# A change to a kernel

A Trainium2 kernel in raw Bass. Each change is traced through the code before it is run; then its result is given, and at the end why.

## The inputs

From the reference program:

~~~python
D_MODEL = 1024
BATCH = 1
SEQ = 128
DEPTH = 2
DEC_BATCH = 1
DEC_SEQ = 512
PAST_LEN = 128
GRID_W = 64
ROPE_BASE = 10000.0
NORM_EPS = 1e-6
NEG_INF = -1e30
QBLOCK = 128
N_BRANCH = 4
BRANCH_W = 256
RET_H = 4
RET_DK = 64
RET_DV = 64
RET_CHUNK = 128
WIN_HQ = 4
WIN_HKV = 2
WIN_HD = 64
WINDOW = 128
WIN_BLOCK = 128
DIFF_H = 4
DIFF_D = 32
DIFF_DV = 2 * DIFF_D
MLA_H = 4
MLA_NOPE = 64
MLA_ROPE = 32
MLA_V = 64
MLA_QRANK = 256
MLA_KVRANK = 128
D_FF = 2816
CONV_W = 3
IN_SPLITS = (RET_H * RET_DK, RET_H * RET_DK, RET_H * RET_DV, RET_H * RET_DV, WIN_HQ * WIN_HD, WIN_HKV * WIN_HD, WIN_HKV * WIN_HD, DIFF_H * 2 * DIFF_D, DIFF_H * 2 * DIFF_D, DIFF_H * DIFF_DV, MLA_QRANK, MLA_KVRANK, MLA_ROPE)
IN_WIDTH = sum(IN_SPLITS)
kernel_name = 'hybrid_diffusion_step'
~~~

The reference program's inputs, by name, type and shape:

~~~text
x_prompt: float32 [1, 128, 1024]
x_sample: float32 [1, 512, 1024]
state_ret: float32 [1, 2, 2, 4, 64, 64]
cache_win_k: float32 [1, 2, 128, 2, 64]
cache_win_v: float32 [1, 2, 128, 2, 64]
cache_diff_k: float32 [1, 2, 128, 4, 64]
cache_diff_v: float32 [1, 2, 128, 4, 64]
cache_mla_ckv: float32 [1, 2, 128, 128]
cache_mla_krope: float32 [1, 2, 128, 32]
c: float32 [1, 1024]
c_ctx: float32 [1024]
w_mod: float32 [2, 1024, 6144]
b_mod: float32 [2, 6144]
g_mix: float32 [2, 1024]
w_in: float32 [2, 1024, 2720]
ret_decay: float32 [2, 2, 4]
win_sink: float32 [2, 4]
diff_lambda: float32 [2, 4, 32]
g_diff: float32 [2, 64]
g_mla_q: float32 [2, 256]
w_mla_uq: float32 [2, 256, 384]
g_mla_kv: float32 [2, 128]
w_mla_ukv: float32 [2, 128, 512]
w_branch: float32 [2, 4, 256, 1024]
w_gate: float32 [2, 1024, 4096]
b_gate: float32 [2, 4096]
w_out: float32 [2, 1024, 1024]
g_ffn: float32 [2, 1024]
w_up: float32 [2, 1024, 5632]
b_up: float32 [2, 5632]
w_conv: float32 [2, 3, 5632]
b_conv: float32 [2, 5632]
w_down: float32 [2, 2816, 1024]
g_final: float32 [1024]
~~~

## The kernel

This version passes the check below. Parts that the changes do not touch are left out, as marked.

~~~python
import math
from contextlib import ExitStack
import numpy as np
import concourse.bass as bass
from concourse import mybir
F32 = mybir.dt.float32
F32R = mybir.dt.float32r
ACT = mybir.ActivationFunctionType
ALU = mybir.AluOpType
AX = mybir.AxisListType
P = 128
D = 1024
KD = D // P
# ... lines 14 to 16 left out
TOK = CTX + LAT
T = TOK // P
NL = LAT // P
HALF = TOK // 2
# ... lines 21 to 27 left out
BW = 256
IN_W = 2720
NB = 4
SCALES = {1: 64 ** -0.5, 2: 32 ** -0.5, 3: 96 ** -0.5}
BANK = 512
PADDED = TOK + 2
# ... lines 34 to 40 stand in the diff
AHEAD = 2
def mlp_order():
    items = []
    for g, (j0, nj) in enumerate(UP_GROUPS):
        first = j0 + (AHEAD if g else 0)
        items += [("up", j) for j in range(first, j0 + nj)]
        if g + 1 < len(UP_GROUPS):
            n0 = UP_GROUPS[g + 1][0]
            items += [("up", j) for j in range(n0, n0 + AHEAD)]
# ... lines 50 to 88 left out
MOD_ORDER = [i for p in range(4) for i in (p, p + 4)] + list(range(8, 24))
PAIR_AT = {(g, dh, kh): 4 * g + 2 * dh + kh for g in range(2) for dh in range(2) for kh in range(2)}
def weight_units(li):
    mod = iter(MOD_ORDER[8 if li else 0:])
    win = lambda g: [("in", (g, half), True, li) for half in range(2)]
    mods = lambda n: [("mod", next(mod), False, li) for _ in range(n)]
    gate = lambda n, mp: [("gate", (n, mp), True, li)]
# ... lines 96 to 102 stand in the diff
    units += [("out", (dh, kh), True, li) for dh in range(2) for kh in range(2)]
    for kind, i in MLP:
        units.append((kind, i, True, li))
        if kind == "down" and i in PAIR_AT and li + 1 < DEPTH:
            units.append(("mod", MOD_ORDER[PAIR_AT[i]], False, li + 1))
    return units
ROW_BANK = ((0, 1, 2, 3, 4), (0, 1, 5, 6, 7))
TURN_BANK = {"in": ((2, 3), (1, 4), (3, 5), (6, 7), (4, 5)), "ffn": ((2, 3), (0, 1), (4, 5), (2, 3), (6, 7))}
# ... lines 111 to 114 left out
CUT = 2 * P
PARTS = (slice(0, CUT), slice(CUT, TOK))
WHOLE = ((0, 0, CTX), (1, CTX, TOK))
LAYER_UNITS = [weight_units(li) for li in range(DEPTH)]
UNITS = [unit for layer in LAYER_UNITS for unit in layer]
UNIT_AT = {(li, kind, i): u for u, (kind, i, _, li) in enumerate(UNITS)}
RAW = 3
WS = 2
EARLY_HOME = {("mod", 1): RAW, ("mod", 5): RAW + 1, ("mod", 3): RAW + 2, ("mod", 7): RAW + 3}
def unit_homes():
    homes, ring = [], 0
    for kind, i, _, li in UNITS:
# ... lines 127 to 132 left out
HOME = unit_homes()
SPLIT_KEYS = [(kind, i) for kind, i, split, _ in LAYER_UNITS[0] if split]
assert SPLIT_KEYS == [(kind, i) for kind, i, split, _ in LAYER_UNITS[1] if split]
N_SPLIT = len(SPLIT_KEYS)
HALF_BY_VECTOR = SPLIT_KEYS.index(("gate", (1, 0)))
def part_slots():
    slots, n = [], 0
    for key in SPLIT_KEYS:
        if key == ("up", 0):
# ... lines 142 to 144 left out
            n += 1
    return slots
SLOT = part_slots()
FLIP = (N_SPLIT - 1) % WS
def part_slot(li, s):
    return WS if SLOT[s] == WS else (SLOT[s] + li * FLIP) % WS
# ... lines 151 to 157 stand in the diff
    return next((v for v in range(u - 1, -1, -1) if HOME[v] == HOME[u]), None)
HEADS = [(br, t, h) for br in (1, 2, 3) for t in range(T) for h in range(4)]
PROBS = {1: 4, 2: 6, 3: 4}
MAPS = []
for a, (br, t, h) in enumerate(HEADS):
    MAPS += [(a, c) for c in range(2 if br == 2 else 1)]
FIRST_MAP = [next(m for m, (b, _) in enumerate(MAPS) if b == a) for a in range(len(HEADS))]
N_MAPS, N_HEADS = len(MAPS), len(HEADS)
EARLY = 10
def fill_order(br):
    n, at = br - 1, (8, 14, 18)[br - 1]
    gate = lambda c: ("gate", 16 * n + c)
# ... lines 170 to 179 stand in the diff
    items += [branch(14), branch(15)]
    for k, where in enumerate((5, 13, 21, 29) if br == 2 else (5, 13, 21, 29, 35, 41)):
        items[where:where] = [mod(k), None]
    if br == 2:
        items = items[1:2] + [None] + items[2:]
    steps = [[item for item in items[i:i + 2] if item] for i in range(0, len(items), 2)]
    if br == 2:
        assert steps[18:] == [[branch(13), gate(15)], [branch(14), branch(15)]], steps[18:]
        steps[18:] = [[branch(13)], [branch(14)], [gate(15)], [branch(15)]]
    return steps
FILL = {br: fill_order(br) for br in (1, 2, 3)}
FILLS = [("gate", c) for c in range(EARLY)]
for br in (1, 2, 3):
    FILLS += ([("gate", 16)] if br == 2 else []) + [item for step in FILL[br] for item in step]
FILL_BANK = {("gate", c): 7 for c in list(range(EARLY)) + [16]}
for br in (1, 2, 3):
    for q, item in enumerate(item for step in FILL[br] for item in step):
        FILL_BANK[item] = (7, 5)[(q + (br == 2)) % 2]
def last_use(br, mp):
    return next(i for i, step in enumerate(FILL[br]) if ("gate", 16 * (br - 1) + 4 * mp + 3) in step)
# ... lines 200 to 215 left out
def build(nc, a, outs):
    (y_prompt, y_sample, o_state, o_win_k, o_win_v, o_diff_k, o_diff_v, o_ckv, o_krope) = outs
    where, n_const = const_at()
    ctx = ExitStack()
    with ctx:
# ... lines 221 to 243 left out
        mod = at("mod", [P, 48, 2])
# ... lines 245 to 264 left out
        BASE = (top[0] + 511) // 512 * 512
# ... lines 266 to 268 left out
        z5 = at("z5", [P, T, 160], offset=FM + 12288)
# ... lines 270 to 310 left out
        sig = at("sig", [P, 2, TOK], offset=BASE + 57344)
# ... lines 312 to 331 left out
        part_out = at("part_out", [P, 2, BANK], offset=BASE + 73728)
        part_down = at("part_down", [P, 2, BANK], offset=BASE + 51392)
        grow = at("grow", [P, 2, D], offset=BASE + 77984)
        mod_turned = at("mod_turned", [P, 4, 32], offset=OTR + 19872)
        gate_row = at("gate_row", [P, BANK], offset=BASE + 85504)
# ... lines 337 to 347 left out
            s, n = where[name]
            return const[:, s + lo:s + (n if hi is None else hi)]
        ident = c("ident")
        ps = ctx.enter_context(nc.psum_tensor("ps", [P, 8 * BANK], F32))
        def state_of(r, n):
            return state0[:, r] if n == (0, NL - 1)[r] else states[:, r, n]
# ... lines 354 to 360 stand in the diff
            return (4 if n // 2 % 2 else 6) * BANK
        def ahead_read(li, n):
            return (mod_done, counts(li)(mod_done, n // 2 + 1)) if n % 2 else (ahead_done, n // 2 + 1)
        def row_cols(t):
            return slice(t * P, t * P + P)
        def tok2(b):
            return ps[:, b * BANK:(b + 2) * BANK].rearrange("p (a n) -> p a n", a=2)[:, :, 0:HALF]
# ... lines 368 to 373 left out
        raw_loaded = [Signal(f"raw_loaded{i}") for i in range(RAW + len(EARLY_HOME))]
# ... lines 375 to 385 left out
        mod_done, scl_done = Signal("mod_ready", 20), Signal("scale_ready", 5)
# ... lines 387 to 389 left out
        z_mm, z_done = Signal("in_product", 6 * T), Signal("z_ready", 6 * T)
        branch_loaded = Signal("branch_loaded", 16 * NB)
        x_stored, x_loaded = Signal("x_stored", 16), Signal("x_loaded", 16 * T)
        g_mm, g_out = Signal("gate_chunk_product", 48), Signal("gate_chunk_ready", 48)
        b_mm, b_read, acc_sum = Signal("branch_chunk_product", 48), Signal("branch_chunk_gated", 48), Signal("gated_sum", 32)
# ... lines 395 to 436 left out
            def now(sig, k):
                assert k > 0
                return li * sig.per + k
# ... lines 440 to 504 left out
        def unit_source(kind, i, li):
            one = slice(li, li + 1)
# ... lines 507 to 521 left out
            if kind == "up":
                src = a["w_up"][one].rearrange("l (k p) (s f) -> p (l k) s f", p=P, s=2)
# ... lines 524 to 559 left out
        def load_rows(issuer, li):
            one = slice(li, li + 1)
            def load(dst, src):
                issuer.dma_start(dst, src).then_inc(rows_in.sem, 16)
            vec = lambda n: a[n][one].rearrange("l (k p) -> (l k) p", p=P)
            taps = lambda w: a["w_conv"][one, w:w + 1].rearrange("l w (k p) -> (l w k) p", p=P)
# ... lines 566 to 571 left out
            load(rows[88:89, 1, :].rearrange("p (a d) -> p a d", a=2), a["g_diff"][one].unsqueeze(1).to_broadcast([1, 2, 64]))
# ... lines 573 to 576 left out
        def _(sp):
            def load_small(li):
                one = slice(li, li + 1)
                loads = [0]
                def load(dst, src):
                    loads[0] += 1
                    sp.dma_start(dst, src).then_inc(small.sem, 16)
                load(decay[:, 0:8], a["ret_decay"][one].rearrange("l r h -> l (r h)").to_broadcast([P, 8]))
                load(sink[:], a["win_sink"][one].to_broadcast([P, 4]))
                load(dlam[:].rearrange("p a b -> p (a b)"), a["diff_lambda"][one].rearrange("l a b -> l (a b)").to_broadcast([P, 128]))
                load(g_mq[:], a["g_mla_q"][one].to_broadcast([P, BW]))
                load(g_mkv[:], a["g_mla_kv"][one].to_broadcast([P, P]))
                for name, lo, n in (("cache_win_k", 0, 128), ("cache_win_v", 128, 128), ("cache_diff_k", 256, 256),
                                    ("cache_diff_v", 512, 256)):
                    load(cache[:, lo:lo + n], a[name][0, one].rearrange("l p h d -> p (l h d)"))
                load(cache[:, 768:896], a["cache_mla_ckv"][0, one].rearrange("l p d -> p (l d)"))
                load(cache[:, 896:928], a["cache_mla_krope"][0, one].rearrange("l p d -> p (l d)"))
                for r in range(2):
                    for j in range(2):
                        load(state0[:, r, j, :], a["state_ret"][0, one, r, 2 * j:2 * j + 2].rearrange("l e d v -> (l e d) v"))
                assert loads[0] == N_SMALL, loads
            sp.dma_start(const[:, 0:P], a["const"][:, 0:P]).then_inc(const_in.sem, 16)
            sp.dma_start(crow[0:8, :], a["c_ctx"].rearrange("(k p) -> k p", p=P)).then_inc(const_in.sem, 16)
            sp.dma_start(crow[8:16, :], a["c"].rearrange("b (k p) -> (b k) p", p=P)).then_inc(const_in.sem, 16)
            def load_start():
                sp.dma_start(x[:, 0:1, :], a["x_prompt"].rearrange("b p d -> p b d")).then_inc(start_loaded[0].sem, 16)
                for t in range(1, T):
                    sp.dma_start(x[:, t:t + 1, :], a["x_sample"][:, (t - 1) * P:t * P, :].rearrange("b p d -> p b d")).then_inc(start_loaded[t].sem, 16)
            for li in range(DEPTH):
                now = counts(li)
                one = slice(li, li + 1)
                for kind, i, _, wl in LAYER_UNITS[li]:
                    u = UNIT_AT[wl, kind, i]
                    if li == 0 and (kind, i) == ("in", (0, 0)):
                        load_start()
                    if li == 0 and (kind, i) == ("gate", (0, 0)):
                        load_small(0)
                        sp.dma_start(const[:, P:n_const], a["const"][:, P:n_const]).then_inc(tables_in.sem, 16)
                    if li + 1 < DEPTH and (kind, i) == ("up", 8):
                        sp.wait_ge(up_mm.sem, now(up_mm, 2))
                        load_rows(sp, li + 1)
                        load_small(li + 1)
                    src, k, n = unit_source(kind, i, wl)
                    dst = raw[HOME[u]][:, 0:k * n].rearrange("p (k n) -> p k n", k=k)
                    if unit_before(u) is not None:
                        for sig, count in raw_released(unit_before(u)):
                            sp.wait_ge(sig.sem, count)
# ... lines 624 to 629 stand in the diff
            sp.dma_start(g_fin[:], a["g_final"].unsqueeze(0).to_broadcast([P, D])).then_inc(gfin.sem, 16)
            for t in range(T - 1):
                sp.wait_ge(y_done.sem, t + 1)
                dst = y_prompt.rearrange("b p d -> p b d") if t == 0 else y_sample[:, (t - 1) * P:t * P, :].rearrange("b p d -> p b d")
                sp.dma_start(dst, y_tm[:, t:t + 1, :]).then_inc(y_out.sem, 16)
            for half in range(2):
                cols = slice(half * BANK, half * BANK + BANK)
                sp.wait_ge(y_done.sem, T + half)
                sp.dma_start(y_sample[:, (NL - 1) * P:NL * P, cols].rearrange("b p d -> p b d"), y_tm[:, T - 1:T, cols]).then_inc(y_out.sem, 16)
            sp.wait_ge(y_out.sem, 16 * (T + 1))
        @block.gpsimd
        def _(pool):
            for li in range(DEPTH):
                now = counts(li)
                for s in range(2 if li == 0 else 1, N_SPLIT):
# ... lines 645 to 647 left out
                    for c0 in range(0, n, 512):
                        c1 = min(n, c0 + 512)
                        ins = nc.gpsimd.tensor_tensor(w_lo[part_slot(li, s)][:, c0:c1], raw[HOME[u]][:, c0:c1], w_hi[part_slot(li, s)][:, c0:c1].bitcast(F32), ALU.subtract)
                    ins.then_inc(lo_done.sem, 1)
        @block.tensor
        def _(pe):
# ... lines 654 to 662 left out
            for li in range(DEPTH):
                now = counts(li)
                def raw_unit(kind, i=0, layer=li):
                    u = UNIT_AT[layer, kind, i]
                    pe.wait_ge(raw_loaded[HOME[u]].sem, loaded_count(u))
                    _, k, n = unit_shape[u]
                    return raw[HOME[u]][:, 0:k * n].rearrange("p (k n) -> p k n", k=k)
                def split_unit(kind, i, layer=li):
                    s = SPLIT_KEYS.index((kind, i))
                    for sig, count in low_ready(layer, s):
                        pe.wait_ge(sig.sem, count)
                    _, k, n = unit_shape[split_at(layer, s)]
                    return [w[part_slot(layer, s)][:, 0:k * n].rearrange("p (k n) -> p k n", k=k) for w in (w_hi, w_lo)]
                def product3(outs2, w_hl, w_at, x_hl, x_at, first, final):
                    for q, (wi, xi) in enumerate(((0, 0), (0, 1), (1, 0))):
                        for out, at_ in zip(outs2, x_at):
                            ins = mm(out, w_at(w_hl[wi]), at_(x_hl[xi]), start=first and q == 0, stop=final and q == 2)
                    return ins
                def mod_rows(layer, i, c0):
                    w = raw_unit("mod", i, layer)
# ... lines 683 to 688 left out
                def mod_direct(i):
                    mod_rows(li, i, mod_col(i))
                def mod_pair(p):
                    if p:
                        pe.wait_ge(mod_done.sem, now(mod_done, p))
                    mod_rows(0, p, pair_col(p))
                    mod_rows(0, p + 4, pair_col(p) + 64)
                def mod_ahead(n, g):
# ... lines 697 to 700 left out
                    if n % 2:
                        sig, count = ahead_read(li + 1, n - 1)
                        pe.wait_ge(sig.sem, count)
# ... lines 704 to 746 left out
                def in_product(g, between=None, behind=()):
                    n, base = G_COLS[g][1], Z_BASE[g]
                    for half in range(2):
                        if (g, half) == (0, 0):
                            pe.wait_ge(lo_vec.sem, 1)
                            w_hl = [w[part_slot(li, 0)][:].rearrange("p (k n) -> p k n", k=4) for w in (w_hi, w_lo)]
                        else:
                            w_hl = split_unit("in", (g, half))
                        sweep = 4 if half == 0 else 3 if g == 0 else 0
                        steps = [(k4, t) for k4 in range(sweep) for t in range(T)] + [(k4, t) for t in range(T) for k4 in range(sweep, 4)]
                        for k4, t in steps:
                            k = 4 * half + k4
                            if (g, k, t) == (0, 1, 0):
                                split_unit("in", (0, 0))
                            if g == 0 and t == 0:
                                pe.wait_ge(h_done.sem, k + 1)
                            b = (base + t) % 8
                            if k == 0 and g in (1, 4) and b < 2:
                                pe.wait_ge(z_done.sem, now(z_done, T * (g - 1) + b + 1))
                            if (k, t, g) == (0, T - 1, 2):
                                pe.wait_ge(ro_done.sem, now(ro_done, T))
                            if k == 0 and g == 5:
                                pe.wait_ge(z_done.sem, now(z_done, 3 * T + b + 1 if b < 5 else 4 * T + b - 4))
                            for q, (xi, wi) in enumerate(((0, 0), (0, 1), (1, 0))):
                                last = mm(bank(b, 0, n), (h_hi, h_lo)[xi][:, k, t * P:(t + 1) * P], w_hl[wi][:, k4, :],
                                          start=k == 0 and q == 0, stop=k == KD - 1 and q == 2)
                            if k == KD - 1:
                                last.then_inc(z_mm.sem, 1)
                                if between and t < 2:
                                    between(1 + t)
                            if (k, t) in behind:
                                behind[k, t]()
                        if half == 0:
                            last.then_inc(half_mm.sem, 1)
                            if between:
                                between(0)
# ... lines 783 to 792 left out
                def ret_norm(part):
# ... lines 794 to 797 left out
                    else:
# ... lines 799 to 801 left out
                        turn_rstd(ret_rec, part - 1, 5).then_inc(rx_mm.sem, 1)
# ... lines 803 to 828 left out
                def fill(item, **part):
                    for other in ahead_on_bank(item):
                        sig, count = left_bank(other)
                        pe.wait_ge(sig.sem, now(sig, count))
# ... lines 833 to 918 left out
                if li == 0:
# ... lines 920 to 928 left out
                    behind = {(k, 4): lambda k=k: behind_channel(k) for k in range(KD - 2)}
# ... lines 930 to 939 left out
                pe.wait_ge(z_done.sem, now(z_done, T + 3))
                fill(("gate", 0))
                for t in range(T):
                    pe.wait_ge(z_done.sem, now(z_done, t + 1))
                    if t >= 2:
                        pe.wait_ge(rt_done.sem, now(rt_done, t - 1))
                    else:
                        pe.wait_ge(z_done.sem, now(z_done, t + 3))
# ... lines 948 to 951 left out
                for t in range(T):
                    pe.wait_ge(kd_done.sem, now(kd_done, t + 1))
                    pe.wait_ge(z_done.sem, now(z_done, T + t + 1))
# ... lines 955 to 962 left out
                fill(("gate", 2))
                for i in range(T + 1):
# ... lines 965 to 974 left out
                    if i < T:
# ... lines 976 to 982 left out
                        fill(("gate", 3 + i))
                    if i:
# ... lines 985 to 990 left out
                        at_ = lambda j, odd: ps[64 * odd:64 * odd + 64, (4 + t % 2) * BANK + j * P:(4 + t % 2) * BANK + (j + 1) * P]
# ... lines 992 to 1001 left out
                in_product(2, ret_norm)
                fill(("gate", 8))
                pe.wait_ge(z_done.sem, now(z_done, 3 * T))
                pe.wait_ge(rope_done.sem, now(rope_done, 1))
                for r in range(3):
# ... lines 1007 to 1009 left out
                    for t in range(T + (r == 2)):
                        if r == 2:
                            src = z[0][:, t, 256:384] if t < T else cache[:, 0:128]
                        else:
                            src = z[0][:, t, r * P:(r + 1) * P]
                        last = tr(bank(b, t * P, t * P + P), src, ident)
                    last.then_inc(qk_mm.sem, 1)
                fill(("gate", 9))
                pe.wait_ge(qk_done.sem, now(qk_done, 3))
# ... lines 1019 to 1030 stand in the diff
                    return ins
                pe.wait_ge(rope_done.sem, now(rope_done, 2))
                pe.wait_ge(z_done.sem, now(z_done, 5 * T + 4))
                for r in range(4):
                    if r == 3:
                        fill(("gate", 16), ks=range(4))
                        pe.wait_ge(qk_done.sem, now(qk_done, 4))
                    b = (4, 0, 2, 4)[r]
                    for t in range(T + (r >= 2)):
                        src = z[0][:, t, r * P:(r + 1) * P] if t < T else cache[:, 256 + (r - 2) * P:256 + (r - 1) * P]
                        if r >= 2 and t >= 4:
                            last = turn_crossed(b, t, src)
                        else:
                            last = tr(bank(b, t * P, t * P + P), src, ident)
                    last.then_inc(qk_mm.sem, 1)
                fill(("gate", 16), ks=range(4, KD))
# ... lines 1047 to 1052 left out
                pe.wait_ge(z_done.sem, now(z_done, 6 * T))
                n_item = [0]
                def slot():
# ... lines 1056 to 1059 left out
                    if k == 2:
                        pe.wait_ge(b_read.sem, now(b_read, 32))
                        pe.wait_ge(mod_done.sem, now(mod_done, 14))
# ... lines 1063 to 1076 left out
                for t in range(T + 1):
                    last = tr(bank(b, t * P, t * P + P), z5[:, t, 0:128] if t < T else cache[:, 768:896], ident)
                last.then_inc(mla_mm.sem, 1)
                b = slot()
                for t in range(T + 1):
                    last = tr(ps[0:32, b * BANK + t * P:b * BANK + t * P + P], z5[:, t, 128:160] if t < T else cache[:, 896:928], ident)
# ... lines 1083 to 1151 left out
                pe.wait_ge(b_read.sem, now(b_read, 48))
                pe.wait_ge(mod_done.sem, now(mod_done, 20))
# ... lines 1154 to 1191 left out
                def up_tile(j):
# ... lines 1193 to 1195 left out
                    for g in range(len(UP_GROUPS) - 1):
                        for odd in range(2):
                            if j == UP_GROUPS[g + 1][0] + AHEAD + odd:
                                pe.wait_ge(down_read.sem, now(down_read, 2 * T * g + (10 if odd else 7)))
                                if odd and li + 1 < DEPTH:
                                    sig, count = ahead_read(li + 1, PAIR_AT[g, 1, 1])
                                    pe.wait_ge(sig.sem, count)
# ... lines 1203 to 1226 left out
                def down_sweep(g, dh, kh, tiles, ks=None):
# ... lines 1228 to 1232 left out
                    for t in tiles:
# ... lines 1234 to 1238 left out
                        if kh == 0 and dh == 1 and t >= 3 and (g, 0, 1) in PAIR_AT and li + 1 < DEPTH:
                            sig, count = ahead_read(li + 1, PAIR_AT[g, 0, 1])
                            pe.wait_ge(sig.sem, count)
# ... lines 1242 to 1284 left out
        def _(sc):
# ... lines 1286 to 1296 left out
            for li in range(DEPTH):
                now = counts(li)
                one = slice(li, li + 1)
                nxt = [0]
                def round_unit():
# ... lines 1302 to 1305 left out
                    sc.wait_ge(raw_loaded[HOME[u]].sem, loaded_count(u))
                    if slot_before(s) is not None:
                        sig, count = parts_released(slot_before(s))
                        sc.wait_ge(sig.sem, now(sig, count))
                    elif li:
                        sig, count = parts_released(max(q for q in range(N_SPLIT) if part_slot(li - 1, q) == part_slot(li, s)))
                        sc.wait_ge(sig.sem, counts(li - 1)(sig, count))
                    act_(w_hi[part_slot(li, s)][:, 0:n], raw[HOME[u]][:, 0:n], ACT.Copy).then_inc(hi_done.sem, 1)
                def round_quarter(q):
# ... lines 1315 to 1317 left out
                    if q == 0:
                        sc.wait_ge(raw_loaded[HOME[u]].sem, loaded_count(u))
                        if slot_before(s) is not None:
                            sig, count = parts_released(slot_before(s))
                            sc.wait_ge(sig.sem, now(sig, count))
# ... lines 1323 to 1326 left out
                def row_rms(which, t, junk):
# ... lines 1328 to 1334 left out
                    src = x[:, t, :] if which == "end" else x[:, t, :].rearrange("p (k n) -> p k n", k=KD)
                    act_(junk, src, ACT.Square, accum_out=st5[:, 2, t:t + 1]).then_inc(squared.sem, 1)
# ... lines 1337 to 1345 left out
                def row_modulated(which, t):
# ... lines 1347 to 1350 left out
                    for k in range(KD // 2):
                        src = bank(TURN_BANK[which][t][k // 4], k % 4 * P, k % 4 * P + P)
                        ins = act_(hn[:, t % 2, k * P:(k + 1) * P], src, ACT.Identity, scale=scl[:, i, k, w:w + 1], bias=mod[:, 24 * i + k, w:w + 1])
                    ins.then_inc(t1_act.sem, 1)
                def row_high(which, t):
                    sc.wait_ge(t1_done.sem, TURN_BASE[li, which] + t + 1)
                    sc.wait_ge(t1_act.sem, ROW_BASE[li, which] - T + t + 1)
                    act_(h_hi[:, :, row_cols(t)], hn[:, t % 2, :].rearrange("p (k n) -> p k n", k=KD), ACT.Copy).then_inc(hh_done.sem, 1)
# ... lines 1359 to 1389 left out
                def mixer_norm():
# ... lines 1391 to 1394 left out
                    for k in range(KD):
                        sc.wait_ge(t1_done.sem, k + 1)
                        act_(h_hi[:, k, :], t1[:, k % 2, :], ACT.Copy).then_inc(hh_done.sem, 1)
                        if k in (3, 6):
                            round_unit()
                def take_z(g, tiles=range(T)):
# ... lines 1401 to 1408 stand in the diff
                    sc.wait_ge(rg_mm.sem, now(rg_mm, t + 1))
                    act_(ret_g[:, :, t * P:(t + 1) * P], bank(6, 0, BW).rearrange("p (k n) -> p k n", k=2), ACT.Tanh, scale=0.5).then_inc(rg_act.sem, 1)
                def ret_root():
                    sc.wait_ge(rv_mm.sem, now(rv_mm, 1))
                    act_(st5[:, 2, :], bank(5, 0, 4 * T), ACT.Sqrt, bias=eps_c[:], scale=1.0 / 64).then_inc(rv_act.sem, 1)
                def take_heads(br, t):
                    sc.wait_ge(pv_mm.sem, now(pv_mm, 2 * (T * (br - 1) + t + 1)))
                    src = bank(6, 0, BW).rearrange("p (k n) -> p k n", k=2)
                    if br == 2:
                        act_(o_sq[:, :, t * P:(t + 1) * P], src, ACT.Square)
                    act_(o_t[br % 2][:, :, t * P:(t + 1) * P], src, ACT.Copy).then_inc(oev_done.sem, 1)
                def load_branch(n):
                    if n:
                        sc.wait_ge(b_mm.sem, now(b_mm, 16 * n))
                    sc.dma_start(w_br[:], a["w_branch"][one, n].rearrange("l (k p) n -> p (l k) n", p=P)).then_inc(branch_loaded.sem, 16)
                def take_gate(q):
                    n, m, half = chunk_at(q)
                    sc.wait_ge(g_mm.sem, now(g_mm, q + 1))
                    if n:
                        sc.wait_ge(b_read.sem, now(b_read, q - 3))
                    dst = gs[:, q % 4, :] if n else acc[:, m, half * HALF:(half + 1) * HALF]
                    act_(dst, bank(FILL_BANK[("gate", q)], 0, HALF), ACT.Tanh, bias=vcol[:, BGATE + 8 * n + m:BGATE + 8 * n + m + 1], scale=0.5)\
                        .then_inc(g_out.sem, 1)
                def attention(br):
                    head0 = 4 * T * (br - 1)
                    for i in range(STEPS):
# ... lines 1435 to 1451 left out
                        if LAG <= i < 4 * T + LAG:
# ... lines 1453 to 1463 left out
                            ins = act_(turned(a_).rearrange("p b q -> p (b q)")[:, 0:min(nk, BANK)], bank(pt_bank(br, a_), 0, min(nk, BANK)), ACT.Copy)
                            if nk > BANK:
                                ins = act_(turned(a_)[:, 4, :], ps[:, TAIL:TAIL + P], ACT.Copy)
# ... lines 1467 to 1504 left out
                for t in range(T):
                    sc.wait_ge(rt_mm.sem, now(rt_mm, t + 1))
                    act_(rqk[:, :, t * P:(t + 1) * P], bank(2 + t % 2).rearrange("p (j n) -> p j n", j=4), ACT.Copy)\
# ... lines 1508 to 1510 left out
                for r in range(2):
                    for j in range(2):
                        store(o_state[0, one, r, 2 * j:2 * j + 2].rearrange("l e d v -> (l e d) v"), state_c[:, 2 * r + j, :])
# ... lines 1514 to 1517 left out
                for t in range(T):
# ... lines 1519 to 1522 left out
                    src = bank(4 + t % 2, 0, BW).rearrange("p (k n) -> p k n", k=2)
                    act_(ret_sq[:, :, t * P:(t + 1) * P], src, ACT.Square)
                    act_(o_t[0][:, :, t * P:(t + 1) * P], src, ACT.Copy).then_inc(ro_done.sem, 1)
                round_unit()
                sc.wait_ge(branch_loaded.sem, now(branch_loaded, 16))
                act_(w0_hi[:].rearrange("p k n -> p (k n)"), w_br[:].rearrange("p k n -> p (k n)"), ACT.Copy).then_inc(w0_high.sem, 1)
# ... lines 1529 to 1532 left out
                sc.wait_ge(z_done.sem, now(z_done, 3 * T))
                store(o_win_k[0, one].rearrange("l p h d -> p (l h d)"), z[0][:, 0, 256:384])
                store(o_win_v[0, one].rearrange("l p h d -> p (l h d)"), z[0][:, 0, 384:512])
                take_gate(8)
                for r in range(3):
                    sc.wait_ge(qk_mm.sem, now(qk_mm, r + 1))
                    if r == 2:
                        for half_ in range(2):
                            for g in range(2):
                                ins = act_(wk_t[64 * half_:64 * half_ + 64, g, :], ps[64 * g:64 * g + 64, 2 * BANK:2 * BANK + KEYS], ACT.Copy)
                        ins.then_inc(qk_done.sem, 1)
                    else:
                        act_(wq_t[:, r, :], bank((4, 0)[r], 0, TOK), ACT.Copy).then_inc(qk_done.sem, 1)
# ... lines 1546 to 1550 left out
                act_(o1_hi[:].rearrange("p k n -> p (k n)"), o_t[1][:].rearrange("p k n -> p (k n)"), ACT.Copy).then_inc(o1_high.sem, 1)
                round_unit()
                take_z(3)
                round_unit()
                sc.wait_ge(z_done.sem, now(z_done, 4 * T))
                store(o_diff_k[0, one].rearrange("l p h d -> p (l h d)"), z[0][:, 0, 256:512])
                round_unit()
# ... lines 1558 to 1570 stand in the diff
                for r in range(4):
                    sc.wait_ge(qk_mm.sem, now(qk_mm, 3 + r + 1))
                    if r >= 2:
                        act_(dk_t[:, r - 2, :], bank((2, 4)[r - 2], 0, KEYS), ACT.Copy).then_inc(qk_done.sem, 1)
                    else:
                        act_(dq_t[:, r, :], bank((4, 0)[r], 0, TOK), ACT.Copy).then_inc(qk_done.sem, 1)
# ... lines 1577 to 1579 left out
                store(o_ckv[0, one].rearrange("l p d -> p (l d)"), z5[:, 0, 0:128])
                store(o_krope[0, one].rearrange("l p d -> p (l d)"), z5[:, 0, 128:160])
                for r in range(2):
                    sc.wait_ge(qk_mm.sem, now(qk_mm, 9))
                    act_(dq_x[:, r, P:TOK], bank(2 * r + 1), ACT.Copy).then_inc(qk_done.sem, 1)
# ... lines 1585 to 1587 left out
                def take(dst, rows_, n, src=None):
# ... lines 1589 to 1591 left out
                    act_(dst, ps[0:rows_, b * BANK:b * BANK + n] if src is None else src(b), ACT.Copy).then_inc(mla_done.sem, 1)
# ... lines 1593 to 1597 left out
                for g in range(4):
                    ins = act_(kr_t[32 * g:32 * g + 32, :], ps[0:32, mla_bank(k) * BANK:mla_bank(k) * BANK + KEYS], ACT.Copy)
# ... lines 1600 to 1619 left out
                def gate_tanh(m):
# ... lines 1621 to 1623 left out
                    act_(two(sig[:, m % 2, :]), tok2(4 * (m % 2)), ACT.Tanh, bias=vcol[:, BGATE + 24 + m:BGATE + 25 + m], scale=0.5)\
                        .then_inc(gate_sig.sem, 1)
                def mix_high(m):
                    sc.wait_ge(mix_acc.sem, now(mix_acc, m + 1))
                    act_(mix_hi[:, m, :], acc[:, m, :], ACT.Copy, scale=0.5).then_inc(mix_h.sem, 1)
# ... lines 1629 to 1641 left out
                act_(o3_hi[:].rearrange("p k n -> p (k n)"), o_t[1][:].rearrange("p k n -> p (k n)"), ACT.Copy).then_inc(o3_high.sem, 1)
                gate_tanh(0)
                sc.wait_ge(branch_loaded.sem, now(branch_loaded, 16 * NB))
                act_(w3_hi[:].rearrange("p k n -> p (k n)"), w_br[:].rearrange("p k n -> p (k n)"), ACT.Copy).then_inc(w3_high.sem, 1)
                sc.wait_ge(grow_t.sem, now(grow_t, 1))
                act_(gate_row[0:KD, :], ps[0:KD, 7 * BANK:8 * BANK], ACT.Copy).then_inc(grow_c.sem, 1)
# ... lines 1648 to 1671 left out
                for kind, j in MLP:
                    if kind == "up":
# ... lines 1674 to 1677 left out
                        for part in range(2):
                            bias = vcol[:, BUP + FFT * part + j:BUP + FFT * part + j + 1]
                            u = u_pad[:, j % 2, part, :]
                            edge, b0, b1 = (CUT, s4 + part, s4 + part + 2) if j < 2 else (HALF, s4 + 2 * part, s4 + 2 * part + 1)
                            for d0, b, c0, n in ((1, b0, 0, CTX), (2 + CTX, b0, CTX, edge - CTX), (2 + edge, b1, 0, TOK - edge)):
                                ins = act_(u[:, d0:d0 + n], bank(b, c0, c0 + n), ACT.Identity, bias=bias)
                        ins.then_inc(up_done.sem, 1)
                    if nxt[0] < N_SPLIT and (kind, j) != ("up", 0):
                        round_unit()
                    if kind == "up":
# ... lines 1688 to 1695 left out
                        act_(a_hi[:, j % ACT_SLOTS, 0:CTX], act[:, 0:CTX], ACT.Copy)
                        act_(a_hi[:, j % ACT_SLOTS, CTX:TOK], act[:, 1 + CTX:1 + TOK], ACT.Copy).then_inc(ah_done.sem, 1)
# ... lines 1698 to 1700 left out
            for t in range(T - 1):
                row_rms("end", t, y_tm[:, t, :])
                if t == 0:
                    sc.wait_ge(x_down.sem, now(x_down, n_down - T))
                    act_(y_tm[:, T - 1, 0:BANK], x[:, T - 1, 0:BANK], ACT.Square, accum_out=st5[:, 3, 0:1]).then_inc(half_square.sem, 1)
            sc.wait_ge(x_down.sem, now(x_down, n_down))
            act_(y_tm[:, T - 1, BANK:D], x[:, T - 1, BANK:D], ACT.Square, accum_out=st5[:, 3, 1:2]).then_inc(end_square.sem, 1)
# ... lines 1708 to 1712 left out
        def _(ve):
# ... lines 1714 to 1733 left out
                ts(vcol[:, BGATE:BGATE + 32], vcol[:, BGATE:BGATE + 32], 0.5, None, ALU.mult).then_inc(vstep.sem, 1)
                ve.wait_ge(vstep.sem, step())
            def row_rstd(n, t):
                ve.wait_ge(rms_done.sem, n)
                V.reciprocal(st5[:, 1, t:t + 1], st5[:, 0, t:t + 1]).then_inc(rstd_done.sem, 1)
            for li in range(DEPTH):
                now = counts(li)
                def take_direct(i):
                    ve.wait_ge(mod_mm.sem, now(mod_mm, i + 1))
                    V.transpose(mod_turned[:, 2:4, :].rearrange("p b r -> p (b r)"), ps[:, mod_col(i):mod_col(i) + 64]).then_inc(vstep.sem, 1)
                    ve.wait_ge(vstep.sem, step())
                    tt(mod[:, 2 * i:2 * i + 2, :], mod_turned[:, 2:4, 0:2],
                       vcol[:, BMOD + 2 * i:BMOD + 2 * i + 2].unsqueeze(2).to_broadcast([P, 2, 2]), ALU.add).then_inc(mod_done.sem, 1)
                def take_ahead(n):
                    ve.wait_ge(mvec_done.sem, li + 2)
                    ve.wait_ge(mod_mm.sem, counts(li + 1)(mod_mm, n + 1))
                    c0, i, half = ahead_col(n), MOD_ORDER[n], slice(2 * (n % 2), 2 * (n % 2) + 2)
                    V.transpose(mod_turned[:, half, :].rearrange("p b r -> p (b r)"), ps[:, c0:c0 + 64]).then_inc(vstep.sem, 1)
                    ve.wait_ge(vstep.sem, step())
                    sig, count = ahead_read(li + 1, n)
                    tt(mod[:, 2 * i:2 * i + 2, :], mod_turned[:, half, 0:2],
                       mcol[:, 2 * i:2 * i + 2].unsqueeze(2).to_broadcast([P, 2, 2]), ALU.add).then_inc(sig.sem, 1)
                    if n % 2:
                        ve.wait_ge(ahead_done.sem, n // 2 + 1)
                        ve.wait_ge(sig.sem, count)
                        scale(0, 2 * (n // 2), 2)
                def take_pair(p):
# ... lines 1761 to 1765 left out
                    for second in range(2):
                        i = p + 4 * second
                        ins = tt(mod[:, 2 * i:2 * i + 2, :], mod_turned[:, 2 * second:2 * second + 2, 0:2],
                                 mcol[:, 2 * i:2 * i + 2].unsqueeze(2).to_broadcast([P, 2, 2]), ALU.add)
                    ins.then_inc(mod_done.sem, 1)
                    ve.wait_ge(mod_done.sem, now(mod_done, p + 1))
                    scale(0, 2 * p, 2)
                def scale(i, k0, n):
                    g0 = (GMIX, GFFN)[i] + k0
                    stt(scl[:, i, k0:k0 + n], mod[:, 24 * i + 8 + k0:24 * i + 8 + k0 + n, :], 1.0,
                        (vcol if i else mcol)[:, g0:g0 + n].unsqueeze(2).to_broadcast([P, n, 2]), ALU.add, ALU.mult).then_inc(scl_done.sem, 1)
                def channel_modulated(k):
                    ve.wait_ge(turn_mm.sem, k + 1)
                    for w, c0, c1 in WHOLE:
                        ins = ts(t1[:, k % 2, c0:c1], bank(5, c0, c1), scl[:, 0, k, w:w + 1], mod[:, k, w:w + 1], ALU.mult, ALU.add)
# ... lines 1781 to 1784 left out
                def row_modulated(layer, which, t):
# ... lines 1786 to 1789 left out
                    for k in range(KD // 2, KD):
                        src = bank(TURN_BANK[which][t][k // 4], k % 4 * P, k % 4 * P + P)
                        ins = ts(hn[:, t % 2, k * P:(k + 1) * P], src, scl[:, i, k, w:w + 1], mod[:, 24 * i + k, w:w + 1], ALU.mult, ALU.add)
# ... lines 1793 to 1882 left out
                def take_branch(q):
                    n, m, half = chunk_at(q)
                    ve.wait_ge(g_out.sem, now(g_out, q + 1))
                    ve.wait_ge(b_mm.sem, now(b_mm, q + 1))
                    to = acc[:, m, half * HALF:(half + 1) * HALF]
                    if n == 0:
                        stt(to, to, 1.0, bank(FILL_BANK[("branch", q)], 0, HALF), ALU.add, ALU.mult).then_inc(b_read.sem, 1)
                    else:
                        part = gprod[:, half * HALF:(half + 1) * HALF]
                        stt(part, gs[:, q % 4, :], 1.0, bank(FILL_BANK[("branch", q)], 0, HALF), ALU.add, ALU.mult).then_inc(b_read.sem, 1)
                        ve.wait_ge(b_read.sem, now(b_read, q + 1))
                        if n > 1:
                            ve.wait_ge(acc_sum.sem, now(acc_sum, q - 31))
                        tt(to, to, part, ALU.add).then_inc(acc_sum.sem, 1)
# ... lines 1897 to 2014 left out
                def centre_values(t):
                    ve.wait_ge(z_done.sem, now(z_done, T + t + 1))
                    centre(z[1][:, t, 0:256].rearrange("p (h d) -> p h d", h=4), 4)
                def keys_decayed(t):
                    ve.wait_ge(z_done.sem, now(z_done, t + 1))
# ... lines 2020 to 2046 left out
                for t in range(T):
# ... lines 2048 to 2050 left out
                    src = ps[:, 2 * (t % 2) * BANK:(2 * (t % 2) + 2) * BANK].rearrange("p (e n) -> p e n", e=2)[:, :, 0:256]
                    tt(st_dec[:, t % 2].rearrange("p (e j) n -> p e (j n)", e=2), src, dmask[:].rearrange("p (e j) n -> p e (j n)", e=2), ALU.mult)\
# ... lines 2053 to 2073 left out
                rope(z[0][:, 1:T, 0:384].rearrange("p t (n c) -> p t n c", c=64), 6, 16, c("c16"), c("s16"),
                     rope_tmp[1][:].rearrange("p t (n c) -> p t n c", c=64),
                     lambda t: ve.wait_ge(z_done.sem, now(z_done, 2 * T + t + 1))).then_inc(rope_done.sem, 1)
# ... lines 2077 to 2083 left out
                ve.wait_ge(branch_loaded.sem, now(branch_loaded, 32))
                pieces = [(w1_hi[0], slice(0, 512))] + [(w1_hi[m - 3], slice(m * P, (m + 1) * P)) for m in range(4, KD)]
                for high, cols in pieces:
                    ins = V.tensor_copy(high[:], w_br[:, :, cols])
                ins.then_inc(w1_high.sem, 1)
                ve.wait_ge(w1_high.sem, now(w1_high, 1))
# ... lines 2090 to 2098 stand in the diff
                ve.wait_ge(prep_act.sem, now(prep_act, 2))
                V.reciprocal(st5[:, 0, 0:T], st5[:, 1, 0:T]).then_inc(vstep.sem, 1)
                ve.wait_ge(vstep.sem, step())
                zq, zk = z[1][:, :, 256:512], z5[:, :, 0:128]
# ... lines 2103 to 2108 stand in the diff
                rope(z5[:, 1:T, 128:160].unsqueeze(2), 1, 8, c("c8"), c("s8"), rope_tmp[4][:], lambda t: None)
                ve.wait_ge(prep_act.sem, now(prep_act, 4))
                V.reciprocal(st5[:, 0, T:2 * T], st5[:, 1, T:2 * T]).then_inc(vstep.sem, 1)
                ve.wait_ge(vstep.sem, step())
                tt(zk, zk, st5[:, 0, T:2 * T].unsqueeze(2).to_broadcast([P, T, P]), ALU.mult).then_inc(vstep.sem, 1)
                ve.wait_ge(vstep.sem, step())
# ... lines 2115 to 2140 left out
                ve.wait_ge(mod_done.sem, now(mod_done, 20))
# ... lines 2142 to 2149 left out
                for m in range(KD):
                    ve.wait_ge(gate_sig.sem, now(gate_sig, m + 1))
                    ve.wait_ge(br_mm.sem, now(br_mm, m + 1))
                    stt(two(gprod[:]), two(sig[:, m % 2, :]), 1.0, tok2(4 * (m % 2) + 2), ALU.add, ALU.mult).then_inc(gate_read.sem, 1)
# ... lines 2154 to 2159 left out
                def add_rows(t, dh, parts, gated, done, n):
                    cols = slice(dh * BANK, dh * BANK + BANK)
# ... lines 2162 to 2267 left out
~~~

## The check

Each version is built for the chip and then run in the instruction-level simulator with its race detector on. The run must end, and the outputs must be finite and agree with the reference within bounds. A version can fail by a data race, a semaphore race, a deadlock, NaN or inf, wrong values, a read of memory that it has not written, or a refusal by the build. The simulator fills memory that was never written with NaN and refuses most reads of bytes that still belong to an earlier tile.

## Change 1, to the kernel above

~~~diff
--- before.py
+++ after.py
@@ -34,7 +34,8 @@
 UB = PADDED + 2
 LAM0 = 0.8 - 0.6
 LAM_DECAY = math.exp(-0.3)
-G_COLS = [(0, 512), (512, 512), (1024, 512), (1536, 512), (2048, 512), (2560, 160)]
+G_COLS = [(0, 512), (512, 512), (1024, 512), (1536, 512), (2304, 336), (2048, 336)]
+LAST_COLS = ((2048, 256), (2640, 80))
 Z_BASE = (0, 5, 0, 0, 5, 2)
 UP_GROUPS = [(0, 8), (8, 8), (16, 6)]
 ACT_SLOTS = 10
@@ -96,7 +97,9 @@
     first, second = win(0)
     units = [first, second] if li else mods(2) + [first] + mods(4) + [second] + mods(2)
     units += win(1) + gate(0, 0) + gate(0, 1) + win(2)
-    units += gate(0, 2) + mods(1) + gate(0, 3) + mods(3) + [("in", (3, 0), True, li)] + mods(2) + [("in", (3, 1), True, li)] + win(4) + win(5)
+    units += gate(0, 2) + gate(0, 3)
+    (third, fourth, fifth) = (win(g) for g in (3, 4, 5))
+    units += third[0:1] + mods(2) + third[1:] + mods(1) + fourth[0:1] + mods(1) + fourth[1:] + mods(1) + fifth[0:1] + mods(1) + fifth[1:]
     units += gate(1, 0) + gate(1, 1) + mods(2) + gate(1, 2) + mods(1) + gate(1, 3) + mods(1) + gate(2, 0)
     units += [("uq", 0, False, li)] + gate(2, 1) + [("ukv", 0, False, li)] + mods(2) + gate(2, 2) + mods(1) + gate(2, 3)
     units += mods(2) + gate(3, 0) + mods(1) + gate(3, 1) + gate(3, 2) + gate(3, 3)
@@ -151,7 +154,8 @@
 def split_at(li, s):
     return UNIT_AT[(li,) + SPLIT_KEYS[s]]
 def unit_loads(u):
-    return 2 if UNITS[u][0] == "up" else 1
+    kind, i = UNITS[u][:2]
+    return 2 if kind == "up" or kind == "in" and i[0] == 5 else 1
 def loaded_count(u):
     return 16 * sum(unit_loads(v) for v in range(u + 1) if HOME[v] == HOME[u])
 def unit_before(u):
@@ -170,10 +174,9 @@
     branch = lambda c: ("branch", 16 * n + c)
     mod = lambda k: ("mod", at + k)
     if br == 1:
-        return [[gate(10)], [branch(0), gate(11)], [branch(1)], [branch(2), mod(0)], [branch(3)], [gate(12)],
-                [branch(4), mod(1)], [branch(5)], [branch(6), mod(2)], [branch(7)], [branch(8), gate(13)], [branch(9), mod(3)],
-                [], [branch(10)], [branch(11), mod(4)], [branch(12)], [], [branch(13), mod(5)], [],
-                [gate(14)], [gate(15)], [branch(14)], [branch(15)]]
+        return [[gate(10)], [branch(0), gate(11)], [branch(1)], [branch(2)], [branch(3)], [gate(12)], [branch(4)], [branch(5)], [branch(6)],
+                [branch(7)], [branch(8)], [gate(13)], [branch(9)], [branch(10)], [branch(11)], [branch(12)], [gate(14)], [], [branch(13)], [],
+                [gate(15)], [branch(14)], [branch(15)]]
     items = [gate(0), gate(1)]
     for c in range(14):
         items += [branch(c), gate(c + 2)]
@@ -354,7 +357,7 @@
         def bank(b, lo=0, hi=BANK):
             return ps[:, b * BANK + lo:b * BANK + hi]
         def mod_col(i):
-            return FILL_BANK[("mod", i)] * BANK
+            return 7 * BANK + 384 + 64 * (i % 2) if i < 14 else FILL_BANK[("mod", i)] * BANK
         def pair_col(p):
             return 7 * BANK + P * (p % 2)
         def ahead_col(n):
@@ -624,6 +627,10 @@
                     for part in range(unit_loads(u)):
                         if kind == "up":
                             sp.dma_start(dst[:, :, part * P:(part + 1) * P], src[:, :, part]).then_inc(raw_loaded[HOME[u]].sem, 16)
+                        elif unit_loads(u) == 2:
+                            (c0, width), d0 = LAST_COLS[part], part * LAST_COLS[0][1]
+                            src = a["w_in"][wl:wl + 1, i[1] * 512:(i[1] + 1) * 512, c0:c0 + width].rearrange("l (k p) n -> p (l k) n", p=P)
+                            sp.dma_start(dst[:, :, d0:d0 + width], src).then_inc(raw_loaded[HOME[u]].sem, 16)
                         else:
                             sp.dma_start(dst, src).then_inc(raw_loaded[HOME[u]].sem, 16)
             sp.wait_ge(up_mm.sem, DEPTH * up_mm.per)
@@ -1019,12 +1026,15 @@
                 pe.wait_ge(ret_o.sem, now(ret_o, 2))
                 attention(1)
                 pe.wait_ge(pt_done.sem, now(pt_done, 4 * T))
-                in_product(3)
+                def mod_between(i):
+                    if i >= 10:
+                        pe.wait_ge(mod_done.sem, now(mod_done, i - 5))
+                    mod_direct(i)
+                in_product(3, behind={(1, 4): lambda: mod_between(8), (3, 4): lambda: mod_between(9), (7, 2): lambda: mod_between(10)})
                 pe.wait_ge(oev_done.sem, now(oev_done, T))
                 pe.wait_ge(b_read.sem, now(b_read, 16))
-                pe.wait_ge(mod_done.sem, now(mod_done, 10))
-                in_product(4)
-                in_product(5)
+                in_product(4, behind={(2, 4): lambda: mod_between(11), (7, 1): lambda: mod_between(12)})
+                in_product(5, behind={(2, 4): lambda: mod_between(13)})
                 def turn_crossed(b, t, src):
                     for half in range(2):
                         ins = mm(ps[64 * (1 - half):64 * (1 - half) + 64, b * BANK + t * P:b * BANK + t * P + P], src[:, 64 * half:64 * half + 64], ident, start=True, stop=True)
@@ -1401,8 +1411,13 @@
                     n, b0 = G_COLS[g][1], Z_BASE[g]
                     for t in tiles:
                         sc.wait_ge(z_mm.sem, now(z_mm, T * g + t + 1))
-                        dst = z5[:, t, :] if g == 5 else z[{1: 1, 4: 1}.get(g, 0)][:, t, :]
-                        act_(dst, bank((b0 + t) % 8, 0, n), ACT.Copy).then_inc(z_done.sem, 1)
+                        b = (b0 + t) % 8
+                        if g >= 4:
+                            first, rest = ((z[1][:, t, 256:512], z5[:, t, 0:80]), (z[1][:, t, 0:256], z5[:, t, 80:160]))[g - 4]
+                            act_(first, bank(b, 0, 256), ACT.Copy)
+                            act_(rest, bank(b, 256, n), ACT.Copy).then_inc(z_done.sem, 1)
+                            continue
+                        act_(z[{1: 1}.get(g, 0)][:, t, :], bank(b, 0, n), ACT.Copy).then_inc(z_done.sem, 1)
                 def store(dst, src):
                     sc.dma_start(dst, src).then_inc(cache_out.sem, 16)
                 def take_ret_gate(t):
@@ -1558,13 +1573,13 @@
                 take_z(4)
                 round_unit()
                 sc.wait_ge(z_done.sem, now(z_done, 5 * T))
-                store(o_diff_v[0, one].rearrange("l p h d -> p (l h d)"), z[1][:, 0, 0:256])
                 act_(sq_q[:], z[1][:, :, 256:512], ACT.Square).then_inc(prep_act.sem, 1)
                 round_unit()
                 sc.wait_ge(prep_in.sem, now(prep_in, 1))
                 act_(st5[:, 1, 0:T], st5[:, 0, 0:T], ACT.Sqrt, bias=eps_c[:], scale=1.0 / BW).then_inc(prep_act.sem, 1)
                 take_z(5)
                 sc.wait_ge(z_done.sem, now(z_done, 6 * T))
+                store(o_diff_v[0, one].rearrange("l p h d -> p (l h d)"), z[1][:, 0, 0:256])
                 act_(sq_kv[:], z5[:, :, 0:128], ACT.Square).then_inc(prep_act.sem, 1)
                 sc.wait_ge(prep_in.sem, now(prep_in, 2))
                 act_(st5[:, 1, T:2 * T], st5[:, 0, T:2 * T], ACT.Sqrt, bias=eps_c[:], scale=1.0 / P).then_inc(prep_act.sem, 1)
@@ -2090,9 +2105,13 @@
                 for high, cols in pieces:
                     ins = tt(w3_lo[:, :, cols], w_br[:, :, cols], high[:].bitcast(F32), ALU.subtract)
                 ins.then_inc(w1_done.sem, 1)
+                take_direct(8)
+                take_direct(9)
                 rope(z[0][:, 1:T, :].rearrange("p t (n c) -> p t n c", c=32), 16, 8, c("c8"), c("s8"),
                      rope_tmp[2][:].rearrange("p t (n c) -> p t n c", c=32),
                      lambda t: ve.wait_ge(z_done.sem, now(z_done, 3 * T + t + 1))).then_inc(rope_done.sem, 1)
+                for i in (10, 11, 12):
+                    take_direct(i)
                 ve.wait_ge(prep_act.sem, now(prep_act, 1))
                 V.tensor_reduce(st5[:, 0, 0:T], sq_q[:], AX.X, ALU.add).then_inc(prep_in.sem, 1)
                 low_weights(("gate", (1, 0)), 1024, 2048, li)
@@ -2103,6 +2122,7 @@
                 tt(zq, zq, st5[:, 0, 0:T].unsqueeze(2).to_broadcast([P, T, BW]), ALU.mult).then_inc(vstep.sem, 1)
                 ve.wait_ge(vstep.sem, step())
                 tt(zq, zq, g_mq[:].unsqueeze(1).to_broadcast([P, T, BW]), ALU.mult)
+                take_direct(13)
                 ve.wait_ge(prep_act.sem, now(prep_act, 3))
                 V.tensor_reduce(st5[:, 0, T:2 * T], sq_kv[:], AX.X, ALU.add).then_inc(prep_in.sem, 1)
                 ve.wait_ge(z_done.sem, now(z_done, 6 * T))
~~~

### Trace

1. The hunks, in order.
 - `G_COLS`: groups 4 and 5 become (2304, 336) and (2048, 336). `LAST_COLS` names group 5's two source runs.
 - `weight_units`: mods 8 to 13 move between the halves of units in(3), in(4) and in(5).
 - `unit_loads`: the units of in(5) take two DMAs.
 - `fill_order(1)`: the mod items are dropped and the steps regrouped.
 - `mod_col`: for i < 14 it becomes bank 7, column 384 + 64*(i%2).
 - Sync engine: a two-part load for in(5).
 - TensorE: `mod_between` runs behind in_product(3), (4) and (5), and `wait_ge(mod_done, 10)` is removed.
 - ScalarE: `take_z` splits its copies for g >= 4, and the `o_diff_v` store moves after z_done 6T.
 - VectorE: `take_direct(8)` to `take_direct(13)` are placed around the rope of group 3 and the reductions.

2. Columns. `IN_SPLITS` sums to 1536 before the diff q, 2048 before the diff v, 2304 before the MLA q, 2560 before ckv, 2688 before krope and 2720 at the end. Group 4 reads 2304..2640, which is the MLA q (256) plus the first 80 of z5. Group 5 reads 2048..2304 plus 2640..2720, which is the diff v plus the last 80 of z5. `take_z` sends the first 256 columns of group 4 to z[1] 256:512 and 256:336 to z5 0:80. For group 5 it sends 256 to z[1] 0:256 and 80 to z5 80:160. Every destination is covered once, and 256 + 80 = 336. This closes.

3. Loads. For in(5), part 0 fills d0 = 0 with width 256, and part 1 fills d0 = 256 with width 80. Each adds 16, and `loaded_count` sums `unit_loads` over the same home, so a reader waits for both. A partial count cannot meet an earlier unit's wait, because `unit_before` holds the load until that unit is released. This closes on `sp.wait_ge(sig.sem, count)`.

4. Moved reads of z. `sq_q` reads z[1] 256:512 after z_done 5T, and group 4 now writes those columns. `sq_kv` reads z5 0:128 after z_done 6T, and both groups are then done. The `o_diff_v` store reads z[1] 0:256, written by group 5, and now follows the 6T wait. The first `act_` of each pair carries no increment, but the second follows it on ScalarE's strict FIFO queue, and the increment sits on an engine instruction. This closes for the printed readers. Later readers of the diff v are left out.

5. mod_done order. The four pairs give 4 counts, so mod 8 makes 5, mod 9 makes 6, mod 10 makes 7, mod 11 makes 8, mod 12 makes 9 and mod 13 makes 10. `mod_between(10)` waits for 5, (11) for 6, (12) for 7 and (13) for 8. Could this lock? VectorE takes 8 and 9 before the rope of group 3. That rope needs z_done 4T, which needs in_product(3) and ScalarE. Mod 10 is issued inside in_product(3) and needs only mod 8 taken. Mod 12 needs mod 10 taken, which follows the rope. Mod 13 needs mod 11 taken, and `take_direct(13)` stands after the take of 12. No cycle appears in the printed lines.

6. Banks of the products. T = 5 and HALF = 320. Group 3 has base 0 and uses banks 0 to 4. Group 4 has base 5, and `b = (base + t) % 8` gives banks 5, 6, 7, 0, 1. Group 5 uses banks 2 to 6. Bank 7 therefore holds tile t = 2 of group 4, columns 0..336. Mods 8 to 13 write bank 7 in 384..448 or 448..512. The bytes are disjoint, so the question is whether the shared bank matters.

7. First trip, mods 8 and 9. Mod 8 is issued behind (1, 4) of in_product(3), in columns 384..448. VectorE waits for its `mod_mm` and runs `V.transpose(..., ps[:, mod_col(i):mod_col(i) + 64])` over all 128 partitions of bank 7. Mod 9 is issued behind (3, 4) in columns 448..512. Does anything hold mod 9 until the transpose of mod 8 has ended? The only candidate is `if i >= 10: pe.wait_ge(mod_done...)`, which skips i = 9. The intervening in_product steps wait on weights, not on VectorE's take. So a TensorE write and a VectorE read of bank 7 are unordered. The Trainium skill's PSUM page says that such a pair on one bank and quadrant raises PSUM_COLLISION even at disjoint columns, and that guarding must go by bank and not by address. Which quadrants mod_rows writes is in left-out lines. `take_direct` uses rows 0:2 of every 32x32 block on all P partitions, so all four quadrants must be written.

8. Middle trips. Mod 10 waits for count 5 (mod 8 taken) while the take of 9 may be reading bank 7. Mod 11, behind (2, 4) of group 4, is followed by k = 3, t = 2, which writes bank 7 again while VectorE may transpose mod 11. Mod 12 is issued behind (7, 1). With sweep 0 in the second half, the next TensorE matmuls are t = 2, k = 4..7 on bank 7, with no wait for mod_done 9. VectorE's read of mod 12 starts on that same `mod_mm`, so these two also run unordered.

9. Last trip. Mod 13 is issued behind (2, 4) of in_product(5). The k == 0 waits there reach z_done 4T + 2 (banks 5 and 6), and ScalarE's read of bank 7 is count 4T + 3. mod_done 8 covers VectorE's take of 11 only. That write, too, is not ordered with ScalarE's copy of bank 7.

10. The start of in_product(3). `b_read` 16 is awaited only after it, so mod 8 may write bank 7 while VectorE still gates a late branch chunk from that bank. The exact `FILL_BANK` parity decides which chunk, but the printed lines give this pair no order either way if it falls in bank 7. By contrast, `mod_pair` waits for every earlier pair, and `mod_ahead` waits for the read of n - 1 before writing n. The `mod_pair` waits order accesses at different columns of one bank.

11. Written bits. At mod 11, tile t = 2 of group 4 has k = 0..2 summed in bank 7, and at mod 12 it has k = 0..3. `start=k == 0 and q == 0` opened it, and it is not closed until k = 7. The PSUM page states that a starting matmul clears the bits of the whole 2 KiB bank in the quadrants it writes. If mod_rows starts its own group, the next z matmul overwrites the partial sum. Its start flag is in left-out lines, but without a start it would add onto whatever older bits and data stand in those columns. Either way this is a second threat.

12. Weighing. Layout, loads and semaphore counts close. The bank 7 sharing does not. Mod 9's write against the take of 8, the tile 2 matmuls against the takes of 11 and 12, and mod 13 against ScalarE's copy all lack a wait. This is met first, already in group 3, before the clobbered accumulation of group 4 could show in an output. The forecast is a PSUM bank conflict from unordered accesses, with a fault from the cleared bits as the next most likely result.

Verdict before the run: it fails with a data race (chance of passing: 10 in 100).

### Result

The version failed with a data race.

~~~text
PsumBankConflict: PSUM bank conflict (core 0): PE WRITE(ps) and the earlier DVE READ(ps) both use PSUM bank 7, partitions 0-31, and nothing orders them: the earlier instruction is DVE instruction #335 and engine PE is only synchronized with DVE instructions through #334.
Prior Instruction I-21774 : DVE TensorScalarPtr wait:S[branch_chunk_product]>=15 out=[dt.float32@acc_50_set+4480:[[5120, 128], [1, 320]]] in=[dt.float32@acc_50_set+4480:[[5120, 128], [1, 320]], 1, dt.float32@ps_set+3584:[[4096, 128], [1, 320]]] op0=AluOpType.add reverse0=False op1=AluOpType.mult reverse1=False apply_transpose=False is_tensor_scalar_addr=False is_scalar_tensor_tensor=True is_tensor_tensor_scan=False negate_second_output=False  update:S[branch_chunk_gated]++1
Current Instruction I-3045 :  PE Matmult wait:S[raw_loaded0]>=96 out=[dt.float32@ps_set+3968:[[4096, 32], [1, 64]]] in=[dt.float32@raw0_53_set:[[2048, 128], [128, 2], [1, 32]], dt.float32@cond_c_65_set+2:[[272, 128], [1, 32]]] start_tensor_calc=True stop_tensor_calc=False tile_size=(128, 32) tile_position=(0, 0) 
~~~

## Trying a fix

Step 10 names it: PE's write at 3968 (bank 7, column 384) is mod 8, and DVE #335, reading 3584 after `branch_chunk_product` 15, is `take_branch(14)`. Steps 7, 8, 9 and 11 name other bank 7 slips; `fill(("gate", 16), ...)` after mod 13 is another.

~~~diff
--- before.py
+++ after.py
@@ -358,5 +358,5 @@
             return ps[:, b * BANK + lo:b * BANK + hi]
         def mod_col(i):
-            return 7 * BANK + 384 + 64 * (i % 2) if i < 14 else FILL_BANK[("mod", i)] * BANK
+            return (4 if i in (11, 12) else 7) * BANK + 384 + 64 * (i % 2) if i < 14 else FILL_BANK[("mod", i)] * BANK
         def pair_col(p):
             return 7 * BANK + P * (p % 2)
@@ -1028,11 +1028,17 @@
                 pe.wait_ge(pt_done.sem, now(pt_done, 4 * T))
                 def mod_between(i):
-                    if i >= 10:
-                        pe.wait_ge(mod_done.sem, now(mod_done, i - 5))
+                    if i == 8:
+                        pe.wait_ge(b_read.sem, now(b_read, 15))
+                    else:
+                        pe.wait_ge(mod_done.sem, now(mod_done, i - 4))
+                    if i in (11, 13):
+                        pe.wait_ge(z_done.sem, now(z_done, 4 * T if i == 11 else 4 * T + 3))
                     mod_direct(i)
                 in_product(3, behind={(1, 4): lambda: mod_between(8), (3, 4): lambda: mod_between(9), (7, 2): lambda: mod_between(10)})
                 pe.wait_ge(oev_done.sem, now(oev_done, T))
                 pe.wait_ge(b_read.sem, now(b_read, 16))
+                pe.wait_ge(mod_done.sem, now(mod_done, 7))
                 in_product(4, behind={(2, 4): lambda: mod_between(11), (7, 1): lambda: mod_between(12)})
+                pe.wait_ge(mod_done.sem, now(mod_done, 9))
                 in_product(5, behind={(2, 4): lambda: mod_between(13)})
                 def turn_crossed(b, t, src):
@@ -1044,4 +1050,5 @@
                 for r in range(4):
                     if r == 3:
+                        pe.wait_ge(mod_done.sem, now(mod_done, 10))
                         fill(("gate", 16), ks=range(4))
                         pe.wait_ge(qk_done.sem, now(qk_done, 4))
~~~

Mod 8 now follows branch 14's read, and each later mod follows the previous take. Mods 11 and 12 use bank 4, free between groups 3 and 5, so tile 2's sum stays intact. Mod 13 follows ScalarE's copy, and gate 16 follows the last take. The printed order shows no cycle. Left-out lines may hide one before `take_direct(8)`, or an early reader or overlap of the regrouped z5 columns. Chance of passing: 73 in 100.

The patched version passed the check.

The pass bears out the missing order in bank 7 and leaves no cycle that the check meets; no chip ran it. The patch is a cure, but no hunk was tested alone. Group 4 now waits for the take of mod 10. That wait closes a pair that the steps listed in the cause do not name: tile 2's first matmul against that take. Mods 11 and 13 repeat `mod_done` counts already awaited.

## Why change 1 failed

The rule, from the PSUM page and the message, is order between two engines per bank and quadrant, even for disjoint columns. Before the change the late `b_read` 16 sufficed: `in_product(3)` uses banks 0 to 4, and the printed code issued no mod inside it. The page measured PSUM_COLLISION and mostly wrong reader data when such accesses overlap, so a run on a chip could go wrong if they overlap in time; that was not run here.

The trace in hindsight. Step 10 named the real pair only as a doubt, and left the chunk to "The exact `FILL_BANK` parity". The printed lines settle it: ("branch", 14) has `q` 20 in the new `fill_order(1)`, and `(7, 5)[(q + (br == 2)) % 2]` gives bank 7.

Step 12 is false in "This is met first, already in group 3" for mod 9 against the take of 8: mod 8 against chunk 14 was met first. Step 1 is false in "mods 8 to 13 move between the halves": mods 10 and 12 stand between groups. Step 7 is false in "The intervening in_product steps wait on weights": the printed weight wait stands at the start of each half, so the `in_product` steps between (1, 4) and (3, 4) wait on nothing. Its conclusion for mod 9 stands.

Step 10's remark on `mod_ahead` is too wide: the printed wait stands under `if n % 2:`.

The message's `start_tensor_calc=True` settles step 11's doubt: a starting mod matmul clears bank 7's bits in the quadrants it writes. Step 11 is false in "without a start it would add onto whatever older bits and data stand in those columns", and so in "Either way": tile 2's own starting matmul had cleared the bits of the whole bank, so mods 11 and 12 without a start would have overwritten their columns. Steps 7 and 11 rested on left-out `mod_rows` lines. The patched version deals with these later faults too: mod 9 waits for the take of 8, mods 11 and 12 use bank 4 after its z read, and mod 13 waits for `z_done` 4T + 3.

To carry over. When a matmul moves into a stretch that did not touch its PSUM bank before, find the other engines' nearest accesses to that bank, before and after it, in the quadrants that it writes. Check that waits order each of them with the matmul, even when the columns are disjoint. Check the matmul's own reader in the same way against the next write to the bank.
